# A change to a kernel

A Trainium2 kernel in Tile. Each change is traced through the code before it is run; then its result is given, and at the end why.

## The inputs

From the reference program:

~~~python
D_MODEL = 1024
BATCH = 1
SEQ = 256
DEPTH = 2
HEAD_DIM = 64
NSA_Q_HEADS = 6
NSA_KV_HEADS = 2
NSA_HPG = NSA_Q_HEADS // NSA_KV_HEADS
NSA_WIDTH = NSA_Q_HEADS * HEAD_DIM
N_BRANCH = 3
NSA_KV_COLS = N_BRANCH * 2 * NSA_KV_HEADS * HEAD_DIM
CMP_BLOCK = 32
CMP_STRIDE = 16
CMP_HIDDEN = 64
SEL_BLOCK = 64
SEL_TOP_N = 16
WINDOW = 512
FORCE_SCORE = 1.0e4
GLA_HEADS = 6
GLA_DK = 32
GLA_DV = 64
GLA_WIDTH = GLA_HEADS * GLA_DV
GLA_GATE_RANK = 16
GLA_GATE_NORM = 16.0
GLA_CHUNK = 64
POOL_WINDOWS = (2, 4, 8, 16)
POOL_GROUPS = 4
POOL_GROUP = 64
POOL_WIDTH = POOL_GROUPS * POOL_GROUP
MIX_WIDTH = NSA_WIDTH + GLA_WIDTH + POOL_WIDTH
SPLIT_SIZES = (NSA_WIDTH, NSA_KV_COLS, NSA_Q_HEADS * N_BRANCH,
               GLA_HEADS * GLA_DK, GLA_HEADS * GLA_DK, GLA_WIDTH, GLA_GATE_RANK, GLA_WIDTH,
               POOL_WIDTH)
P_IN = sum(SPLIT_SIZES)
D_FF = 4 * D_MODEL
ROPE_THETA = 500000.0
ROPE_DIM = HEAD_DIM // 4
Q_BLOCK = 128
SEL_Q_BLOCK = 32
LN_EPS = 1e-5
CONV_A = 4
def setup_inputs(seed=0):
    out = dict(first_inputs(seed))
    for name, value in second_inputs(seed + 1).items():
        if name != "x":
            out[name + "_2"] = value
    return out
def setup_inputs(seed=0):
    import zlib
    import numpy as np
    out = dict(_drawn_inputs(seed))
    spreads = {}
    factors = {'gla_b_gate': 8.0,
     'gla_norm_g': 8.0,
     'pool_scale': 8.0,
     'l0_lru_b_a_2': 39.829,
     'l0_lru_b_x_2': 8.0,
     'l0_ffn_conv_b_2': 5.399,
     'l1_ssm_conv_b_2': 7.753,
     'l1_ffn_conv_b_2': 8.0,
     'cmp_pos': 4.088}
    for name, (base, spread) in spreads.items():
        noise = np.random.default_rng([zlib.crc32(name.encode()), seed]).standard_normal(out[name].shape)
        drawn = base * np.exp(spread * noise) if base else spread * noise
        out[name] = __import__('jax').numpy.asarray(drawn.astype(out[name].dtype))
    for name, factor in factors.items():
        out[name] = (out[name] * factor).astype(out[name].dtype)
    return out
~~~

## The kernel

This version passes the check below. Parts that the changes do not touch are left out, as marked.

~~~python
from contextlib import ExitStack
import numpy as np
import concourse.bass as bass
import concourse.tile as tile
from concourse import mybir
F32 = mybir.dt.float32
F32R = mybir.dt.float32r
U32 = mybir.dt.uint32
AF = mybir.ActivationFunctionType
OP = mybir.AluOpType
AX = mybir.AxisListType
PSUM = bass.MemoryType.PSUM
L = 2
D = 1024
T1 = 256
NEG = -1.0e30
# ... lines 17 to 23 stand in the diff
    n = m // (128 * per)
    a = w.reshape(k // 128, 128, n, per, 128)
    return np.ascontiguousarray(a.transpose(2, 1, 3, 0, 4)).reshape(n, 128, -1)
def _row_chunks(w, nk):
    k, m = w.shape
    a = w.reshape(k // (128 * nk), nk, 128, m)
# ... lines 30 to 33 left out
def _w_in_groups():
    q0, kv0, gt0, gq0, gk0, gv0, gl0, og0, pu0 = OFF[:9]
    kv = lambda b, j, g: list(kv0 + ((b * 2 + j) * 2 + g) * 64 + np.arange(64))
# ... lines 37 to 39 left out
    g_q += list(gl0 + np.arange(16))
    g_v = [c for b in (1, 2) for g in range(2) for c in kv(b, 1, g)]
    g_gv = list(gv0 + np.arange(384))
    fm = [c for g in range(2) for c in kv(0, 1, g)]
    for p in range(3):
        fm += list(gq0 + p * 64 + np.arange(64)) + list(gk0 + p * 64 + np.arange(64))
    fm += list(og0 + np.arange(384)) + list(pu0 + np.arange(256))
    return [np.array(g) for g in (g_k, g_q, g_v, g_gv)], np.array(fm)
TM, FMC = _w_in_groups()
TMC = [len(g) for g in TM]
def prep1(i, add, vec):
    x = np.asarray(i["x"])[0]
    add("xT", _row_chunks(x.T, 8)[0])
    for l in range(L):
# ... lines 54 to 69 left out
        c1 = np.asarray(i["cmp_w1"])[l].reshape(2, 16, 128, 64)
        add(f"cw1{l}", np.ascontiguousarray(c1.transpose(2, 0, 1, 3)).reshape(128, 2048))
# ... lines 72 to 88 left out
def consts1(add):
    add("ident", np.eye(128, dtype=np.float32))
    p = np.arange(128)
    add("ones", np.ones((128, 128), np.float32))
    bd = np.zeros((128, 128), np.float32)
    bd[:64, :64] = bd[64:, 64:] = 1.0 / 64
    add("ones64", bd)
# ... lines 96 to 103 stand in the diff
    cs, sn = np.cos(ang.astype(np.float64)), np.sin(ang.astype(np.float64))
    tab = np.concatenate([cs, cs, -sn, sn], 1).astype(np.float32).reshape(2, 128, 32)
    add("rope", np.ascontiguousarray(tab.transpose(1, 0, 2)).reshape(128, 64))
    gm = ((p[:, None] // 64 == p[None] // 64) & (p[:, None] <= p[None])).astype(np.float32)
    add("gmask", gm)
# ... lines 109 to 111 left out
    t = np.arange(256)
    ic = np.stack([np.stack([1.0 / np.minimum(t + 1, w) for w in ws]) for ws in ((2, 4), (8, 16))])
    ic = np.repeat(ic, 64, axis=1)
    add("icnt", np.ascontiguousarray(ic.transpose(1, 0, 2)).astype(np.float32).reshape(128, 512))
def view(ap, off, dims):
    return bass.AP(tensor=ap.tensor, offset=ap.offset + off, ap=[list(ap.ap[0])] + [list(d) for d in dims])
def weights(a):
# ... lines 119 to 121 left out
    for l in range(L):
        tok = lambda n: all_(f"win{l}_{n}", 2 * TMC[n])
        yield from all_(f"winx{l}")
        yield from tok(1)
        yield f"winf{l}", 8, 1024
        yield from tok(0)
        yield f"winf{l}", 0, 1024
        yield from tok(2)
        yield from tok(3)
# ... lines 131 to 150 left out
class Kern:
    def __init__(self, ctx, tc, a, vecs, nvec):
        self.ctx, self.tc, self.nc, self.a, self.vecs = ctx, tc, tc.nc, a, vecs
        E = ctx.enter_context
# ... lines 155 to 162 left out
    def tables(self, name, behind=None):
        with self.tc.issue_after(behind.ins) if behind else ExitStack():
# ... lines 165 to 181 left out
    def bank(self, tag="d"):
        return self.pp.tile([128, 512], F32, tag=tag, bufs=self.BANKS[tag], name=tag)
# ... lines 184 to 202 left out
    def advance(self):
# ... lines 204 to 208 left out
        for s in range(0, n, piece):
# ... lines 210 to 212 left out
            nc.vector.tensor_tensor(l, raw[:, s:s + piece], h, op=OP.subtract)
# ... lines 214 to 216 left out
    def warm(self, n, x, behind=None):
        with self.tc.issue_after(behind.ins) if behind else ExitStack():
# ... lines 219 to 222 left out
        mm = self.nc.tensor.matmul
        mm(out, lhsT=lh, rhs=rh, start=first, stop=False, **kw)
        mm(out, lhsT=lh, rhs=rl, start=False, stop=False, **kw)
        self.pe = mm(out, lhsT=ll, rhs=rh, start=False, stop=last, **kw)
    def split(self, xh, xl, x):
        self.nc.scalar.activation(xh, x, AF.Copy)
        self.nc.vector.tensor_tensor(xl, x, xh, op=OP.subtract)
    def layernorm(self, pool, h, g, b, xh, xl, after=None, nd=7):
        nc = self.nc
        V, A = nc.vector, nc.scalar
# ... lines 233 to 237 left out
        if xh is not None:
            gb = view(self.vec, self.vecs[g], [[1, 8], [8, 2]])
            assert self.vecs[b] == self.vecs[g] + 8
            self.split(*(x[:, :, 256:258] for x in self.X), gb)
        def first(k, y):
            if k == 0:
# ... lines 244 to 247 left out
                V.tensor_tensor(h[:, 0], z0, csb, op=OP.subtract)
# ... lines 249 to 254 left out
        def head():
# ... lines 256 to 259 left out
            V.scalar_tensor_tensor(m2, st[:, 256:512], 1.0 / D, m2, op0=OP.mult, op1=OP.subtract)
# ... lines 261 to 263 left out
            for k in range(3):
                V.tensor_tensor(h[:, k], h[:, k], m, op=OP.subtract)
        def stats(k):
            if xh is not None:
                A.activation(xh[:, k], h[:, k], AF.Copy, scale=self.v(g, k))
                V.scalar_tensor_tensor(xl[:, k], h[:, k], self.v(g, k), xh[:, k], op0=OP.mult, op1=OP.subtract)
# ... lines 270 to 279 left out
            else:
                mm = nc.tensor.matmul
                if k == nd:
                    state["st"] = self.bank()
                    mm(state["st"], lhsT=self.ones, rhs=acc, start=True, stop=False, skip_group_check=True)
                st = state["st"]
                mm(st[:, 0:256], lhsT=self.ones, rhs=h[:, k], start=False, stop=k == 7, skip_group_check=True)
                last = mm(st[:, 256:512], lhsT=self.ones, rhs=sq, start=False, stop=k == 7, skip_group_check=True)
# ... lines 288 to 291 left out
        def finish():
            m, rs = self.mrs
            for k in range(8):
                V.scalar_tensor_tensor(h[:, k], h[:, k], self.v(g, k), rs, op0=OP.mult, op1=OP.mult)
                if xh is not None:
                    A.activation(xh[:, k], h[:, k], AF.Identity, bias=self.v(b, k))
                    V.scalar_tensor_tensor(xl[:, k], h[:, k], self.v(b, k), xh[:, k], op0=OP.add, op1=OP.subtract)
# ... lines 299 to 301 left out
                if k + 3 < 8:
                    V.tensor_tensor(h[:, k + 3], h[:, k + 3], m, op=OP.subtract)
# ... lines 304 to 307 left out
    def gemm_x(self, chunks, normal=False):
        n = 256 if normal else 258
        ps = [self.gbank()[:, :n] for _ in range(4)]
        k = 0
        for c in range(chunks.shape[0]):
            for wh, wl in self.wchunk(chunks[c]):
                for j in range(2):
                    for m in range(4):
                        s = slice(j * 512 + m * 128, j * 512 + m * 128 + 128)
# ... lines 317 to 319 left out
    def normed(self, ps):
        V, A = self.nc.vector, self.nc.scalar
# ... lines 322 to 325 left out
        V.scalar_tensor_tensor(t, m, w[:, 0:1], ps[:, 0:256], op0=OP.mult, op1=OP.subtract)
        V.tensor_tensor(t, t, rs, op=OP.mult)
        return t, w[:, 1:2]
    def first_block(self, h, after, late):
        with ExitStack() as c:
            E, tc = c.enter_context, self.tc
            self.c1 = E(tc.tile_pool(name="c1", bufs=1))
            xh, xl = (x[:, :, 0:256] for x in self.X)
            nc = self.nc
            z = self.c1.tile([128, 6, 128], F32, name="azero")
# ... lines 336 to 343 left out
            self.vec = self.c1.tile([128, self.nvec[0]], F32, name="vec1")
            nc.sync.dma_start(self.vec, self.a["vec1"])
            self.k1 = k
            def consts(*names):
                for n in names:
                    k[n] = self.cload(n, self.c1)
            self.minus = self.c1.tile([128, 128], F32R, name="minus")
            nc.scalar.activation(self.minus, self.ident, AF.Copy, scale=-1.0)
# ... lines 352 to 357 stand in the diff
            for l in range(L):
                with ExitStack() as c2:
                    self.p1 = c2.enter_context(tc.tile_pool(name="p1", bufs=1))
                    self.w1 = c2.enter_context(tc.tile_pool(name="w1", bufs=2))
                    finish = self.mix1(l, h, xh, xl, finish)
                with ExitStack() as c2:
                    self.p1 = c2.enter_context(tc.tile_pool(name="p1f", bufs=1))
                    self.w1 = c2.enter_context(tc.tile_pool(name="w1f", bufs=2))
                    finish = self.ffn1(l, h, xh, xl, after, finish)
            finish()
    def mix1(self, l, h, xh, xl, finish):
        nc, a, p1, w1, k1 = self.nc, self.a, self.p1, self.w1, self.k1
        mm = nc.tensor.matmul
        tr = lambda out, in_: nc.tensor.transpose(out, in_, self.ident[:in_.shape[0], :in_.shape[0]])
        V, A = nc.vector, nc.scalar
        ps = self.gemm_x(a[f"winx{l}"], l == 0)
        if l:
            finish()
        sm = p1.tile([128, 64 + 64 + 256 + 192], F32, name="sml", tag="sml", bufs=1)
        (nc.scalar if l else nc.sync).dma_start(sm, a[f"sm{l}"])
        cw1 = p1.tile([128, 2, 16, 64], F32, name="cw1", tag="cw1", bufs=1)
        cw = lambda eng: eng.dma_start(cw1.rearrange("p a b c -> p (a b c)"), a[f"cw1{l}"])
        rst = p1.tile([64, 768], F32, name="rst", tag="kT")
        if l:
            cw(nc.scalar)
            nc.scalar.dma_start(rst, a["rst"])
        def stage(i):
            if l == 0:
                with self.tc.issue_after(self.dma.ins):
                    self.consts[i]()
                    if i == 0:
                        nc.sync.dma_start(rst, a["rst"])
                    if i == 1:
                        cw(nc.sync)
        w2, pos, pw, wg2 = sm[:, 0:64], sm[:, 64:128], sm[:, 128:384], sm[0:16, 384:576]
        def tok(n, evac, hooks={}):
            C = TMC[n]
            ps = [self.bank("a"), self.bank("a")]
            ap = a[f"win{l}_{n}"]
            nk = 8 // ap.shape[0]
            for i in range(ap.shape[0]):
                pcs = self.wchunk(ap[i], 2 * C)
                for j in range(nk):
                    k = i * nk + j
                    wh, wl = pcs[j // 2]
                    c = slice((j % 2) * C, (j % 2) * C + C)
                    rh, rl = wh[:, c], wl[:, c]
                    for t in range(2):
                        s = slice(t * 128, t * 128 + 128)
                        mm(ps[t][:, :C], lhsT=xh[:, k, s], rhs=rh, start=k == 0, stop=False)
                        mm(ps[t][:, :C], lhsT=xh[:, k, s], rhs=rl, start=False, stop=False)
                        self.pe = mm(ps[t][:, :C], lhsT=xl[:, k, s], rhs=rh, start=False, stop=k == 7)
                    if k in hooks:
                        behind(hooks[k])
            for t in range(2):
                evac(t, ps[t])
        def behind(f, *args):
            with self.tc.issue_after(self.pe.ins):
                return f(*args)
        def fm(n, evac):
            (wh, wl), = self.wchunk(a[f"winf{l}"][n])
            ps = self.mbank()[:, :256]
            for k in range(8):
                s = slice(k * 128, k * 128 + 128)
                self.mm3(ps, wh[:, s], wl[:, s], xh[:, k], xl[:, k], k == 0, k == 7)
            evac(ps)
        def rope(x):
            tab = k1["rope"]
            ra = w1.tile([128, 2, 6, 16], F32, name="ra", tag="ra", bufs=1)
            rb = w1.tile([128, 2, 6, 16], F32, name="rb", tag="rb", bufs=1)
            cosb = view(tab, 0, [[32, 2], [0, 6], [1, 16]])
            sa = view(tab, 16, [[32, 2], [0, 6], [1, 8]])
            sb = view(tab, 24, [[32, 2], [0, 6], [1, 8]])
# ... lines 431 to 434 left out
        def to_T(dst, src):
            for j in range(3):
                b = self.bank()
                for t in range(2):
                    tr(b[:, t * 128:t * 128 + 128], src[:, t, 2 * j:2 * j + 2].rearrange("p a b -> p (a b)"))
                A.activation(dst[:, j], b[:, :256], AF.Copy)
        mh = p1.tile([128, 8, 256], F32R, name="mh", tag="mh")
        ml = p1.tile([128, 8, 256], F32R, name="ml", tag="ml")
        qsb = p1.tile([128, 2, 6, 64], F32, name="qsb", tag="tb")
        gsb = p1.tile([128, 2, 34], F32, name="gsb", tag="gsb")
        qT = p1.tile([128, 3, 256], F32, name="qT", tag="qT")
# ... lines 446 to 448 left out
        gq = p1.tile([64, 3, 256], F32, name="gq", tag="gq")
        gk = p1.tile([64, 3, 256], F32, name="gk", tag="gk")
        def ev_g(p, ps):
            s, b = self.normed(ps) if l else (ps, None)
            for i, t in enumerate((gq, gk)):
                r = slice(i * 64, i * 64 + 64)
# ... lines 455 to 466 left out
        tok(1, ev_q)
# ... lines 468 to 472 left out
        def gates():
            b = self.bank()
            for t in range(2):
                tr(b[0:16, t * 128:t * 128 + 128], gsb[:, t, 18:34])
            A.activation(glT, b[0:16, :256], AF.Copy)
        behind(gates)
        rope(qsb)
        sg = p1.tile([128, 2, 18], F32, name="sg", tag="sg")
        V.tensor_scalar(sg, gsb[:, :, 0:18], -1.0, 80.0, op0=OP.mult, op1=OP.min)
        self.sigm_from_neg(sg, sg)
        pl = p1.tile([128, 2, 256], F32, name="pl", tag="pl")
        ic = k1["icnt"].rearrange("p (a b) -> p a b", a=2)
        def pool(p):
            u = up[:, p]
            s2, s4, s8 = (w1.tile([128, 512], F32, name="P", tag="P", bufs=3) for _ in range(3))
            V.tensor_tensor(s2[:, 2:272], u[:, 2:272], u[:, 1:271], op=OP.add)
            if p == 0:
                lo, hi = s2, s4
                V.tensor_tensor(s4[64:128, 4:272], s2[64:128, 4:272], s2[64:128, 2:270], op=OP.add)
            else:
# ... lines 493 to 496 left out
            V.tensor_tensor(pl[0:64, p], lo[0:64, 16:272], ic[0:64, p], op=OP.mult)
            V.tensor_tensor(pl[64:128, p], hi[64:128, 16:272], ic[64:128, p], op=OP.mult)
            V.tensor_tensor(pl[:, p], pl[:, p], u[:, 16:], op=OP.subtract)
        def pooled():
            for p in range(2):
# ... lines 502 to 505 left out
                self.split(mh[:, p], ml[:, p], t)
        G = []
        def front():
            G.extend(self.gla_front(l, gq, gk, glT, wg2, rst))
            for p in range(2):
                pool(p)
        ksb = p1.tile([128, 2, 6, 64], F32, name="ksb", tag="gos")
        tok(0, lambda t, ps: A.activation(ksb[:, t].rearrange("p a b -> p (a b)"), ps[:, :384], AF.Copy),
            {HOOKS[0]: front, HOOKS[1]: lambda: to_T(qT, qsb), HOOKS[2]: pooled})
        rope(ksb)
# ... lines 516 to 526 stand in the diff
                for par in range(2):
                    for g in range(2):
                        s = slice(g * 64, g * 64 + 64)
                        V.tensor_tensor(tb[j][par * 64:par * 64 + 64, :, g, :],
                                        view(src[s], par, [[2, 16], [16, 15]]),
                                        view(pos[s], j * 32 + par, [[2, 16], [0, 15]]), op=OP.add)
        def hidden():
# ... lines 534 to 536 left out
                    mm(hp[j * 64:j * 64 + 64, 0:30], lhsT=cw1[:, j, i], rhs=tb[j][:, i].rearrange("p a b -> p (a b)"),
                       start=i == 0, stop=i == 15)
            hu = w1.tile([128, 30], F32, name="hu", tag="hu")
            A.activation(hx, hp[:, 0:30], AF.Copy)
            V.tensor_tensor(hu, hx, hx, op=OP.mult)
            V.tensor_scalar(hu, hu, -2.0 * 0.7978845608028654 * 0.044715, -2.0 * 0.7978845608028654, op0=OP.mult, op1=OP.add)
# ... lines 543 to 566 stand in the diff
            og = w1.tile([128, 256], F32, name="og", tag="og")
            fm(4 + p, lambda ps, og=og: A.activation(og, ps, AF.Copy))
            V.tensor_scalar(gs[:, p], og, -1.0, 80.0, op0=OP.mult, op1=OP.min)
            self.sigm_from_neg(gs[:, p], gs[:, p])
            V.scalar_tensor_tensor(gs[:, p], og, self.v(f"ng{l}", p), gs[:, p], op0=OP.mult, op1=OP.mult)
            V.tensor_tensor(gs[:, p], gs[:, p], gos[:, p], op=OP.mult)
            self.split(mh[:, 2 + p], ml[:, 2 + p], gs[:, p])
        first, shift, add, stats, finish = self.layernorm(self.nrm, h, f"ln1_g{l}", f"ln1_b{l}", xh, xl, nd=6)
# ... lines 575 to 577 left out
        self.gemm(a[f"wouta{l}"], 5, 2, mh[:, 0:5], ml[:, 0:5], first, shift)
        self.gemm(a[f"woutb{l}"], 3, 4, mh[:, 5:8], ml[:, 5:8], last, bank=self.gbank)
        return finish
    def gemm(self, chunks, nk, per, xh, xl, sink, shift=None, N=256, bank=None):
        pp = max(d for d in range(1, per + 1) if per % d == 0 and d * nk <= 8)
        m = 0
        for c in range(chunks.shape[0]):
            for wh, wl in self.wchunk(chunks[c], pp * nk * 128):
                for i in range(pp):
                    o = (bank or self.mbank)()[:, :N]
                    for k in range(nk):
                        s = slice((i * nk + k) * 128, (i * nk + k) * 128 + 128)
# ... lines 590 to 594 left out
    def ffn1(self, l, h, xh, xl, after, finish):
        nc, a, p1, w1 = self.nc, self.a, self.p1, self.w1
        V, A = nc.vector, nc.scalar
# ... lines 598 to 612 left out
        first, shift, add, stats, finish = self.layernorm(self.nrm, h, f"ln2_g{l}", f"ln2_b{l}", *nxt)
        for m in range(8):
            o = self.gbank()[:, :256]
            for half in range(2):
                pcs = self.wchunk(a[f"wdn{l}"][m * 2 + half])
                for j in range(16):
                    k = half * 16 + j
                    wh, wl = pcs[j // 8]
                    s = slice((j % 8) * 128, (j % 8) * 128 + 128)
# ... lines 622 to 624 left out
            first(m, o)
            stats(m)
        return finish
    def sigm_from_neg(self, out, nx):
        A = self.nc.scalar
# ... lines 630 to 636 stand in the diff
        nm = self.k1["nmask"]
# ... lines 638 to 670 stand in the diff
                    gp = slice(g * 64, g * 64 + 64)
                    sp = self.bank("a")
                    P = w1.tile([128, 512], F32, name="P", tag="P", bufs=3)
                    m = w1.tile([128, 2], F32, name="m2", tag="m2", bufs=4)
                    sm = w1.tile([128, 2], F32, name="s2", tag="s2", bufs=4)
                    for b in range(2):
                        mm(sp[:, b * W:b * W + W], lhsT=qT[gp, h, q], rhs=kT[gp, 1 + b, 0:W], start=True, stop=True)
                    for b in range(2):
                        c = slice(b * W, b * W + W)
                        V.tensor_tensor_reduce(P[:, c], sp[:, c], nm[:, 128 * t:128 * t + W], scale=-0.125, scalar=3.0e38,
                                               op0=OP.add, op1=OP.min, accum_out=m[:, b:b + 1])
                        A.activation(P[:, c], P[:, c], AF.Exp, scale=-1.0, bias=m[:, b:b + 1], accum_out=sm[:, b:b + 1])
                    V.reciprocal(sm, sm)
                    V.tensor_tensor(sm, sm, view(sg, t * 18 + 6 + s, [[6, 2]]), op=OP.mult)
                    for b in range(2):
                        V.tensor_scalar(P[:, b * W:b * W + W], P[:, b * W:b * W + W], sm[:, b:b + 1], None, op0=OP.mult)
                    nb = 2 * (t + 1)
                    pt = self.bank("b")
                    for j in range(nb):
                        tr(pt[:, j * 128:j * 128 + 128], P[:, j * 128:j * 128 + 128])
                    PT = p1.tile([128, 512], F32, name="PT", tag=("gq", "gk")[g])
                    A.activation(PT[:, :2 * W], pt[:, :2 * W], AF.Copy)
                    oo = o[gp, h * 128:h * 128 + 128]
                    for j in range(nb):
                        b, kb = j // (t + 1), j % (t + 1)
                        mm(oo, lhsT=vsb[:, kb, b * 128 + g * 64:b * 128 + g * 64 + 64], rhs=PT[:, j * 128:j * 128 + 128],
                           start=False, stop=j == nb - 1, skip_group_check=True)
            ov = o[:, 0:384].rearrange("p (h q) -> p h q", h=3)
            self.split(mh[:, 5:8, q], ml[:, 5:8, q], ov)
    def gla_front(self, l, gq, gk, glT, wg2, rst):
        nc, p1, w1, k1 = self.nc, self.p1, self.w1, self.k1
        mm, V, A = nc.tensor.matmul, nc.vector, nc.scalar
# ... lines 703 to 713 left out
        A.activation(y, y, AF.Exp, scale=-1.0)
        A.activation(y, y, AF.Ln, bias=1.0)
        V.scalar_tensor_tensor(x, x, 0.0, y, op0=OP.min, op1=OP.subtract)
        V.tensor_tensor_scan(f(y), rst, f(x), 0.0, op0=OP.mult, op1=OP.add)
        A.activation(e, y, AF.Exp, scale=1.0 / 16)
        V.tensor_copy(dc, view(e, 63, [[256, 3], [64, 4]]))
        V.scalar_tensor_tensor(e, gq, 32.0 ** -0.5, e, op0=OP.mult, op1=OP.mult)
        A.activation(x, y, AF.Exp, scale=-1.0 / 16)
        V.tensor_tensor(x, gk, x, op=OP.mult)
        ke = gq
        V.tensor_tensor(ke.rearrange("p a (c t) -> p (a c) t", t=64), view(y, 63, [[64, 12], [0, 64]]),
                        y.rearrange("p a (c t) -> p (a c) t", t=64), op=OP.subtract)
        A.activation(ke, ke, AF.Exp, scale=1.0 / 16)
        V.tensor_tensor(ke, gk, ke, op=OP.mult)
        return e, x, kt, dc
    def gla_ends(self, ke, G):
        b = self.bank()
        for t in range(2):
            for p in range(3):
                self.nc.tensor.transpose(b[:, t * 192 + p * 64:t * 192 + p * 64 + 64], ke[:, p, t * 128:t * 128 + 128],
                                         self.ident[0:64, 0:64])
        self.nc.scalar.activation(G[2].rearrange("p a t -> p (a t)"), b[:, 0:384], AF.Copy)
    def gla_back(self, l, G, gv, gos):
        nc, p1, w1, k1 = self.nc, self.p1, self.w1, self.k1
        mm, V, A = nc.tensor.matmul, nc.vector, nc.scalar
        qd, ki, kt, dc = G
        S = self.S
        for n in range(3):
            b = self.bank()
            r = slice((n % 2) * 64, (n % 2) * 64 + 64)
# ... lines 744 to 746 left out
            for i in range(2):
                d = slice(i * 32, i * 32 + 32)
# ... lines 749 to 752 left out
                else:
                    V.tensor_tensor(o, S[d, n - 1, :, i * 64:i * 64 + 64], view(dc[d], n, [[4, 3], [0, 64]]), op=OP.mult)
                    V.tensor_tensor(o, o, ds, op=OP.add)
        for t in range(2):
            q = slice(t * 128, t * 128 + 128)
            az = self.asb
            for e in range(2):
                b = self.bank()
                r = slice(e * 32, e * 32 + 32)
                for p in range(3):
                    mm(b[:, p * 128:p * 128 + 128], lhsT=ki[r, p, q], rhs=qd[r, p, q], start=True, stop=True)
                V.copy_predicated(az[:, e:6:2], view(k1["gmask"], 0, [[0, 3], [1, 128]]).bitcast(U32),
                                  b[:, 0:384].rearrange("p (a t) -> p a t", a=3))
            o = self.bank()
            for p in range(3):
                c = slice(p * 128, p * 128 + 128)
                for i in range(2):
                    h = 2 * p + i
                    mm(o[i * 64:i * 64 + 64, c], lhsT=gv[:, t, h * 64:h * 64 + 64], rhs=az[:, h], start=True, stop=False,
                       skip_group_check=True)
                for ch in range(2):
                    n = 2 * t + ch
                    if n:
                        mm(o[:, p * 128 + ch * 64:p * 128 + ch * 64 + 64], lhsT=S[:, n - 1, p], rhs=qd[:, p, n * 64:n * 64 + 64],
                           start=False, stop=ch == 1, skip_group_check=True)
# ... lines 778 to 783 left out
            mm(b[:, 0:384], lhsT=self.k1["ones64"], rhs=sf, start=True, stop=True)
# ... lines 785 to 790 left out
def prep2(i, add, vec):
    g = lambda n: np.asarray(i[n + "_2"])
    add("metaT", _row_chunks(g("meta_tokens").T, 8)[0])
    for l in range(2):
        for n in ("mix_pre_norm", "mix_post_norm", "ffn_pre_norm", "ffn_post_norm"):
            vec(f"{n}{l}", _cols(g(f"l{l}_{n}")))
        cw, cb = g(f"l{l}_ffn_conv_w"), g(f"l{l}_ffn_conv_b")
        for j in range(3):
            vec(f"fcw{j}{l}", _cols(cw[j]))
        vec(f"fcb{l}", _cols(cb))
# ... lines 801 to 808 left out
    cols = np.concatenate([512 + np.arange(512), 1024 + np.arange(1024), 3072 + np.arange(256), q])
# ... lines 810 to 828 left out
    o = [np.repeat(np.arange(6144, 6176)[None], 4, 0).ravel()]
# ... lines 830 to 832 left out
    o += [np.arange(x, x + 128) for x in order]
# ... lines 834 to 845 left out
def consts2(add):
    p = np.arange(128)[:, None]
    n = np.arange(16)[None]
    a = np.arange(128)[None]
    neg = lambda ok, dist: np.where(ok, -dist, NEG)
# ... lines 851 to 865 left out
class Kern2(Kern):
    def run(self, out):
        nc, a, tc = self.nc, self.a, self.tc
        E = self.ctx.enter_context
# ... lines 870 to 883 left out
        def late():
# ... lines 885 to 887 left out
        after, done = self.prenorm(h, lambda k: v2[:, w + k:w + k + 1], 0)
        self.first_block(x, after, late)
# ... lines 890 to 892 left out
        for l in range(2):
# ... lines 894 to 896 left out
            with ExitStack() as c2:
                self.p1 = c2.enter_context(tc.tile_pool(name=f"mx{l}", bufs=1))
                self.w1 = c2.enter_context(tc.tile_pool(name=f"mw{l}", bufs=2))
# ... lines 900 to 905 left out
            with ExitStack() as c2:
                self.p1 = c2.enter_context(tc.tile_pool(name=f"ff{l}", bufs=1))
                self.w1 = c2.enter_context(tc.tile_pool(name=f"fw{l}", bufs=2))
# ... lines 909 to 937 left out
    def prenorm(self, h, w, lo):
# ... lines 939 to 941 left out
        def after(k):
            x = h[:, k, lo:]
            nc.scalar.activation(self.X[0][:, k, lo:], x, AF.Copy, scale=w(k))
            nc.vector.scalar_tensor_tensor(self.X[1][:, k, lo:], x, w(k), self.X[0][:, k, lo:], op0=OP.mult, op1=OP.subtract)
# ... lines 946 to 963 left out
        def feed(k, ps, first=True, last=True):
# ... lines 965 to 982 left out
    def gemm_k(self, chunks, M, x, banks):
        nk = 8 // chunks.shape[0]
        for k in range(8):
# ... lines 986 to 989 left out
            for m, ps in enumerate(banks):
                s = slice((k % per) * M + m * 128, (k % per) * M + m * 128 + 128)
                self.mm3(ps, wh[:, s], wl[:, s], x[0][:, k], x[1][:, k], k == 0, k == 7)
    def ffn2(self, l, h, rs, lo, lo2, feed):
        nc, a, p1, w1 = self.nc, self.a, self.p1, self.w1
        V, A = nc.vector, nc.scalar
        N, N2 = T2 - lo, T2 - lo2
        sh = N - N2
        X = [x[:, :, lo:] for x in self.X]
        z = [p1.tile([128, 8, T2], F32R, name=f"fz{i}") for i in range(2)]
        Z = [x[:, :, lo:] for x in z]
# ... lines 1001 to 1022 left out
        ps = [self.gbank()[:, :N] for _ in range(4)]
# ... lines 1024 to 1027 left out
        for j in range(2, NF):
# ... lines 1029 to 1032 left out
            for wh, wl in self.wchunk(a[f"fupb{l}"][j - 2]):
                o.append(self.gbank()[:, :N])
                for k in range(8):
                    s = slice(k * 128, k * 128 + 128)
# ... lines 1037 to 1041 left out
        for m in range(8):
# ... lines 1043 to 1051 left out
            for (wh, wl), ks in seq:
                for j, k in enumerate(ks):
                    s = slice(j * 128, j * 128 + 128)
# ... lines 1055 to 1057 left out
    def gemm8(self, chunks, xh, xl, N, sink, bank=None):
        m = 0
        for c in range(chunks.shape[0]):
            for wh, wl in self.wchunk(chunks[c]):
                o = (bank or self.mbank)()[:, :N]
                for k in range(8):
                    s = slice(k * 128, k * 128 + 128)
# ... lines 1065 to 1067 left out
    def conv4(self, y, o, pre, t):
        self.nc.scalar.activation(y, o, AF.Identity, scale=self.v(f"{pre}cw3", t), bias=self.v(f"{pre}cb", t))
# ... lines 1070 to 1072 left out
    def softplus(self, x, tmp):
        nc = self.nc
        V, A = nc.vector, nc.scalar
        e, w, ln = (tmp[:, i] for i in range(3))
        A.activation(e, x, AF.Abs)
        A.activation(e, e, AF.Exp, scale=-1.0)
        V.tensor_scalar(w, e, 1.0, None, op0=OP.add)
        last = A.activation(ln, w, AF.Ln)
        V.scalar_tensor_tensor(w, w, -1.0, e, op0=OP.add, op1=OP.subtract)
        V.tensor_tensor(ln, ln, w, op=OP.subtract)
        V.scalar_tensor_tensor(x, x, 0.0, ln, op0=OP.max, op1=OP.add)
        return last
    def griffin(self, h, rs, feed):
        nc, a, p1, w1 = self.nc, self.a, self.p1, self.w1
        V, A, mm = nc.vector, nc.scalar, nc.tensor.matmul
        X = self.X
        Z = [p1.tile([128, 8, T2], F32R, name=f"az{i}") for i in range(2)]
# ... lines 1090 to 1094 left out
        tr = p1.tile([128, 8, T2], F32, name="ltr", tag="ltr")
        tt = p1.tile([128, 8, T2], F32, name="ltt")
        ps = [self.bank(t)[:, :T2] for t in ("a", "a", "b", "c")]
# ... lines 1098 to 1119 left out
        def lru_gates(k):
            ti = w1.tile([128, T2], F32, name="lti", tag="ll1", bufs=3)
            for j, dst in ((0, tr[:, k]), (1, ti)):
# ... lines 1123 to 1127 left out
            return A.activation(tt[:, k], tr[:, k], AF.Tanh, scale=sp[:, k:k + 1], bias=sp[:, k:k + 1])
        def lru(k):
# ... lines 1130 to 1132 left out
            V.tensor_tensor(l1, tt[:, k], l1, op=OP.subtract)
            A.activation(l1, l1, AF.Exp, scale=0.5)
            V.tensor_tensor(l1, l1, xc[:, k], op=OP.mult)
            A.activation(tr[:, k], tr[:, k], AF.Exp, scale=sp[:, k:k + 1], bias=sp[:, k:k + 1])
            V.tensor_tensor_scan(l1, tr[:, k], l1, 0.0, op0=OP.mult, op1=OP.add)
# ... lines 1138 to 1143 left out
        kT = p1.tile([128, T2], F32, name="akT")
        vT = p1.tile([128, T2], F32, name="avT")
        qT = p1.tile([128, 8, T2], F32, name="aqT")
        vA = p1.tile([128, 2, 128], F32, name="avA")
        vM = p1.tile([16, 128], F32, name="avM")
        def ev_qkv(m, o):
            if m == 0:
                A.activation(kT[:, 0:128], o[:, 144:272], AF.Copy)
                A.activation(kT[:, 128:256], o[:, 16:144], AF.Copy)
                A.activation(kT[:, 256:272], o[:, 0:16], AF.Copy)
# ... lines 1154 to 1161 left out
            else:
                A.activation(qT[:, m - 2], o, AF.Copy, scale=slope[:, 18 + m - 2:19 + m - 2])
# ... lines 1164 to 1172 left out
        V.tensor_copy(qM, qT[:, :, 0:16])
        def softmax(P, m, hs, nsk, scales):
            n = P.shape[1]
            V.tensor_tensor(m[:, 0, :n], m[:, 0, :n], hs, op=OP.mult)
            V.tensor_tensor(m[:, 0, :n], m[:, 0, :n], nsk, op=OP.min)
            V.tensor_tensor(m[:, 1, :n], m[:, 0, :n], nsk, op=OP.subtract)
            A.activation(m[:, 1, :n], m[:, 1, :n], AF.Exp)
            for i in range(n):
                A.activation(P[:, i], P[:, i], AF.Exp, scale=scales[i], bias=m[:, 0, i:i + 1],
# ... lines 1182 to 1184 left out
        def scores(P, sc, b, m):
            V.tensor_tensor_reduce(P, sc, b, scale=-0.125, scalar=3.0e38, op0=OP.add, op1=OP.min, accum_out=m)
        def attend(blk, kv, hb):
            W = 272 if blk else 144
# ... lines 1189 to 1191 left out
            kp = slice(kv * 64, kv * 64 + 64)
            P = p1.tile([128, 4, T2], F32, name="aP", tag=("az0", "az1")[kv])[:, :, :W]
            m = w1.tile([128, 3, 4], F32, name="am", tag="am")
            h0 = kv * 8 + hb * 4
            for i in range(4):
                sc = self.bank("a")
                mm(sc[:, :W], lhsT=qT[kp, hb * 4 + i, q0:q0 + 128], rhs=kT[kp, k0:272], start=True, stop=True)
                scores(P[:, i], sc[:, :W], bt, m[:, 0, i:i + 1])
            softmax(P, m, slope[:, h0:h0 + 4], ns[:, h0:h0 + 4], [-s for s in SLOPES[h0:h0 + 4]])
            nb = 2 if blk else 1
            for i in range(4):
                V.tensor_scalar(P[:, i], P[:, i], m[:, 2, i:i + 1], None, op0=OP.mult)
# ... lines 1204 to 1206 left out
            for i in range(4):
                nc.tensor.transpose(pm[0:16, i * 128:i * 128 + 128], P[:, i, 128 * nb:128 * nb + 16], self.ident)
            A.activation(PM, pm[0:16], AF.Copy)
            per = 2 if blk else 4
            for i0 in range(0, 4, per):
                pt = self.bank("b")
                for i in range(per):
                    for j in range(nb):
                        c = (i * nb + j) * 128
                        nc.tensor.transpose(pt[:, c:c + 128], P[:, i0 + i, j * 128:j * 128 + 128], self.ident)
# ... lines 1217 to 1219 left out
            mm(o[kp], lhsT=vM[:, kp], rhs=PM, start=True, stop=False, skip_group_check=True)
            for i in range(4):
                for j in range(nb):
                    vv = vA[:, (1 - j) if blk else 0, kp]
                    mm(o[kp, i * 128:i * 128 + 128], lhsT=vv, rhs=PT[:, i, j], start=False, stop=j == nb - 1,
                       skip_group_check=True)
            ov = o[kp].rearrange("p (a t) -> p a t", a=4)
            s = slice(hb * 4, hb * 4 + 4)
            self.split(yb[0][kp, s, q0:q0 + 128], yb[1][kp, s, q0:q0 + 128], ov)
        def attend_meta(kv):
            kp = slice(kv * 64, kv * 64 + 64)
            sc = self.bank("a")
            mm(sc[:, 0:16], lhsT=qM[kp].rearrange("p a b -> p (a b)"), rhs=kT[kp, 256:272], start=True, stop=True)
            P = w1.tile([128, 1, 16], F32, name="aPq", tag="aPq")
            m = w1.tile([128, 3, 4], F32, name="am", tag="am")
            scores(P[:, 0], sc[:, 0:16], bias[:, 416:432], m[:, 0, 0:1])
            softmax(P, m, slope[:, 16 + kv:17 + kv], ns[:, 16 + kv:17 + kv], [slope[:, 26 + kv:27 + kv]])
            V.tensor_scalar(P[:, 0], P[:, 0], m[:, 2, 0:1], None, op0=OP.mult)
            pt = self.bank("b")
            nc.tensor.transpose(pt[0:16, 0:128], P[:, 0], self.ident)
# ... lines 1240 to 1254 left out
    def mamba(self, h, rs, feed):
        nc, a, p1, w1 = self.nc, self.a, self.p1, self.w1
        V, A, mm, tr = nc.vector, nc.scalar, nc.tensor.matmul, nc.tensor.transpose
        X = self.X
        Z = [p1.tile([128, 8, T2], F32R, name=f"sz{i}") for i in range(2)]
# ... lines 1260 to 1264 left out
        mh = [X, Z]
# ... lines 1266 to 1271 left out
        V.tensor_tensor(dt, g0[0], rs, op=OP.mult)
        A.activation(dt, dt, AF.Identity, bias=self.v("dtb"))
# ... lines 1274 to 1276 left out
        V.tensor_scalar(da, dt, na, None, op0=OP.mult)
        V.tensor_tensor_scan(cs, rst, da, 0.0, op0=OP.mult, op1=OP.add)
# ... lines 1279 to 1281 left out
        V.tensor_copy(lc, view(cs[0:32], 15, [[128, 2]]))
# ... lines 1283 to 1285 left out
        cT = p1.tile([128, 2, 64], F32, name="scT")
        c0 = p1.tile([16, 64], F32, name="sc0")
        b = self.bank("b")
        for c in range(2):
            tr(b[:, c * 64:c * 64 + 64], cs[0:64, 16 + 128 * c:144 + 128 * c], self.ident[0:64, 0:64])
        tr(b[0:16, 128:192], cs[0:64, 0:16], self.ident[0:64, 0:64])
        A.activation(cT.rearrange("p a b -> p (a b)"), b[:, 0:128], AF.Copy)
# ... lines 1293 to 1299 left out
        V.tensor_tensor(w0, last[0:16, :, 0], c0[:, 0:32], op=OP.subtract)
        V.tensor_tensor(wc, last[:, :, 1], cT[:, 0, 0:32], op=OP.subtract)
# ... lines 1302 to 1313 left out
        def ends():
# ... lines 1315 to 1318 left out
            V.tensor_tensor(wc, wc, cT[:, 0, 32:64], op=OP.mult)
        def decays(g):
# ... lines 1321 to 1325 left out
            with self.tc.issue_after(self.last.ins if g == 1 else self.silus[-1].ins):
# ... lines 1327 to 1333 left out
                W = w1.tile([128, 2, 4, 128], F32, name="sW", tag="sW")
                W0 = w1.tile([16, 4, 16], F32, name="sW0", tag="sW0")
                for c in range(2):
                    for i in range(4):
                        A.activation(W[:, c, i], csb[:, i, 16 + 128 * c:144 + 128 * c], AF.Relu, scale=-1.0,
                                     bias=cT[:, c, 4 * g + i:4 * g + i + 1])
                V.tensor_tensor(W0, csb[0:16, :, 0:16], view(c0, 4 * g, [[1, 4], [0, 16]]), op=OP.subtract)
# ... lines 1341 to 1389 left out
        def ssd(g, B, C, x, zz, yb, W, W0, e2):
            cb = self.bank("b")
            for c in range(2):
                s = slice(16 + 128 * c, 144 + 128 * c)
                mm(cb[:, c * 128:c * 128 + 128], lhsT=B[:, s], rhs=C[:, s], start=True, stop=True)
            mm(cb[0:16, 256:272], lhsT=B[:, 0:16], rhs=C[:, 0:16], start=True, stop=True)
            cm = w1.tile([128, 272], F32, name="scm", tag="scm", bufs=1)
            V.tensor_tensor(cm[:, 0:256].rearrange("p (c l) -> p c l", c=2), cb[:, 0:256].rearrange("p (c l) -> p c l", c=2),
                            view(tri, 0, [[0, 2], [1, 128]]), op=OP.mult)
            V.tensor_tensor(cm[0:16, 256:272], cb[0:16, 256:272], tri[0:16, 0:16], op=OP.mult)
            V.tensor_tensor(W, W, view(cm, 0, [[128, 2], [0, 4], [1, 128]]), op=OP.mult)
            V.tensor_tensor(W0, W0, view(cm[0:16], 256, [[0, 4], [1, 16]]), op=OP.mult)
# ... lines 1402 to 1496 left out
    for prep, consts, name in ((prep1, consts1, "vec1"), (prep2, consts2, "vec2")):
# ... lines 1498 to 1523 left out
~~~

## The check

Each version is built for the chip and then run in the instruction-level simulator with its race detector on. The run must end, and the outputs must be finite and agree with the reference within bounds. A version can fail by a data race, a semaphore race, a deadlock, NaN or inf, wrong values, a read of memory that it has not written, or a refusal by the build. The simulator fills memory that was never written with NaN and refuses most reads of bytes that still belong to an earlier tile. Tile gives a tile its slot at its first write; tiles of one tag take their slots in the order in which the code first writes them, while other ready work may be reordered; a deadlock over slots is found when the kernel is built. The race detector takes semaphore waits and drains, with what follows from them, as order. Queue order serves between TensorE's matmuls and transposes, except in the row-tile case below; on another engine it does not order a compute instruction's write after an earlier compute instruction's read, whatever the distance. It also counts as data races, when nothing orders them, two engines on one PSUM bank and 32-partition quadrant, reads included; two matmuls from different row tiles of one tiling mode into one bank and quadrant; and two Pool instructions in which different Q7 cores both read or both write the same 16 partitions, the cores being counted from each operand's start partition. A wait on an engine's compute instruction covers its earlier compute instructions. Most reads of SBUF or PSUM bytes last written under another tensor's name are refused, padding included.

## Change 1, to the kernel above

~~~diff
--- before.py
+++ after.py
@@ -17,7 +17,7 @@
 ALPHA = float(4.0 ** 0.25)
 LN_EPS = 1e-5
 WARM = 12
-HOOKS = 1, 4, 6, 1, 6, 3
+HOOKS = 1, 5, 7, 2, 7, 4, 4
 EPS = 1e-6
 def _fm_chunks(w, per):
     k, m = w.shape
@@ -96,8 +96,8 @@
     j = np.arange(256)
     m1 = np.where(j[None] <= 128 + p[:, None], 0, NEG)
     m0 = np.where(p[None] <= p[:, None], 0, NEG)
-    n = np.arange(15)
-    c = [np.where(16 * n[None] + 31 <= t0 + p[:, None], 0, NEG) for t0 in (0, 128)]
+    n = np.arange(16)
+    c = [np.where((n[None] < 15) & (16 * n[None] + 31 <= t0 + p[:, None]), 0, NEG) for t0 in (0, 128)]
     add("nmask", np.concatenate([m0, m1, c[0], c[1]], 1).astype(np.float32))
     inv = (np.float32(500000.0) ** (-np.arange(8, dtype=np.float32) * np.float32(2.0) / np.float32(16))).astype(np.float32)
     ang = (np.arange(256, dtype=np.float32)[:, None] * inv[None]).astype(np.float32)
@@ -352,6 +352,10 @@
             self.consts = [lambda: consts("rope", "icnt"), lambda: consts("ones64", "nmask", "gmask"), late]
             self.S = self.c1.tile([64, 3, 3, 128], F32, name="S")
             nc.gpsimd.memset(self.S, 0.0)
+            self.kcb = self.c1.tile([128, 32], F32, name="kcb")
+            nc.gpsimd.memset(self.kcb, 0.0)
+            self.hxz = self.c1.tile([128, 2, 96], F32, name="hxz")
+            nc.gpsimd.memset(self.hxz, 0.0)
             self.upad = self.c1.tile([128, 2, 272], F32, name="upad")
             nc.gpsimd.memset(self.upad, 0.0)
             finish = None
@@ -516,11 +520,9 @@
         kT = p1.tile([128, 3, 256], F32, name="kT", tag="kT")
         vcT = p1.tile([128, 256], F32, name="vcT", tag="vcT")
         fm(0, lambda ps: A.activation(vcT, ps, AF.Copy))
-        behind(self.gla_ends, gq, G)
         tb = [p1.tile([128, 16, 2, 15], F32, name=f"tb{j}", tag=f"tb{j}") for j in range(2)]
         hx = w1.tile([128, 30], F32, name="hx", tag="hx")
-        kc = p1.tile([128, 15], F32, name="kc", tag="kc")
-        vc = p1.tile([15, 128], F32, name="vc", tag="vc")
+        vc = p1.tile([96, 128], F32, name="vc", tag="vc")
         def blocks():
             to_T(kT, ksb)
             for j, src in enumerate((kT[:, 0], vcT)):
@@ -543,24 +545,26 @@
             V.tensor_tensor(hu, hu, hx, op=OP.mult)
             V.tensor_scalar(hu, hu, 80.0, None, op0=OP.min)
             self.sigm_from_neg(hu, hu)
-            V.tensor_tensor(hx, hx, hu, op=OP.mult)
+            V.tensor_tensor(hx[0:64], hx[0:64], hu[0:64], op=OP.mult)
+            for g in range(2):
+                b = lambda x: view(x[64:128], g * 15, [[0, 3], [1, 15]])
+                V.tensor_tensor(view(self.hxz[64:128], g * 96 + g * 16, [[32, 3], [1, 15]]), b(hx), b(hu), op=OP.mult)
         def compressed():
             cb = self.bank()
             for g in range(2):
                 mm(cb[g * 64:g * 64 + 64, 0:15], lhsT=w2[0:64], rhs=hx[0:64, g * 15:g * 15 + 15], start=True, stop=True)
             vb = self.bank()
             for g in range(2):
-                mm(vb[0:15, g * 64:g * 64 + 64], lhsT=hx[64:128, g * 15:g * 15 + 15], rhs=w2[64:128],
-                   start=True, stop=True)
-            A.activation(kc, cb[:, 0:15], AF.Copy)
-            A.activation(vc, vb[0:15, 0:128], AF.Copy)
+                mm(vb[0:96, g * 64:g * 64 + 64], lhsT=self.hxz[64:128, g], rhs=w2[64:128], start=True, stop=True)
+                A.activation(self.kcb[g * 64:g * 64 + 64, g * 16:g * 16 + 15], cb[g * 64:g * 64 + 64, 0:15], AF.Copy)
+            A.activation(vc, vb[0:96, 0:128], AF.Copy)
         vsb = p1.tile([128, 2, 256], F32, name="vsb", tag="vsb")
-        tok(2, lambda t, ps: A.activation(vsb[:, t], ps[:, :256], AF.Copy), {HOOKS[3]: blocks, HOOKS[4]: hidden})
+        tok(2, lambda t, ps: A.activation(vsb[:, t], ps[:, :256], AF.Copy), {HOOKS[3]: blocks, HOOKS[4]: hidden, HOOKS[6]: lambda: self.gla_ends(gq, G)})
         gv = p1.tile([128, 2, 384], F32, name="gv", tag="tb")
         tok(3, lambda t, ps: A.activation(gv[:, t], ps[:, :384], AF.Copy), {HOOKS[5]: compressed})
         gos = p1.tile([128, 3, 256], F32, name="gos", tag="gos")
         self.gla_back(l, G, gv, gos)
-        self.nsa(l, qT, kT, kc, vsb, vc, sg, mh, ml)
+        self.nsa(l, qT, kT, vsb, vc, sg, mh, ml)
         big = p1.tile([128, 2048], F32, name="big", tag="cw1")
         gs = big[:, 0:768].rearrange("p (a t) -> p a t", a=3)
         for p in range(3):
@@ -630,7 +634,7 @@
         A.activation(out, nx, AF.Exp)
         A.activation(out, out, AF.Ln, bias=1.0)
         A.activation(out, out, AF.Exp, scale=-1.0)
-    def nsa(self, l, qT, kT, kc, vsb, vc, sg, mh, ml):
+    def nsa(self, l, qT, kT, vsb, vc, sg, mh, ml):
         nc, p1, w1 = self.nc, self.p1, self.w1
         mm, V, A = nc.tensor.matmul, nc.vector, nc.scalar
         tr = lambda out, in_: nc.tensor.transpose(out, in_, self.ident)
@@ -638,33 +642,30 @@
         for t in range(2):
             W = 128 * (t + 1)
             q = slice(t * 128, t * 128 + 128)
-            P = w1.tile([128, 6, 15], F32, name="pc", tag="pc")
-            for g in range(2):
-                sc = self.bank()
-                for h in range(3):
-                    mm(sc[:, h * 16:h * 16 + 15], lhsT=qT[g * 64:g * 64 + 64, h, q], rhs=kc[g * 64:g * 64 + 64],
-                       start=True, stop=True)
-                V.scalar_tensor_tensor(P[:, g:6:2], sc[:, 0:48].rearrange("p (s n) -> p s n", n=16)[:, :, 0:15], 0.125,
-                                       view(nm, 384 + 15 * t, [[0, 3], [1, 15]]), op0=OP.mult, op1=OP.add)
+            P = w1.tile([128, 6, 16], F32, name="pc", tag="pc")
+            sc = self.bank()
+            for h in range(3):
+                mm(sc[:, h * 32:h * 32 + 32], lhsT=qT[:, h, q], rhs=self.kcb, start=True, stop=True)
+            V.scalar_tensor_tensor(P, sc[:, 0:96].rearrange("p (s n) -> p s n", n=16), 0.125,
+                                   view(nm, 384 + 16 * t, [[0, 6], [1, 16]]), op0=OP.mult, op1=OP.add)
             m = w1.tile([128, 6], F32, name="cm", tag="cm")
             V.tensor_reduce(m, P, axis=AX.X, op=OP.max)
             V.tensor_scalar(m, m, -1.0e25, None, op0=OP.max)
-            V.tensor_tensor(P, P, view(m, 0, [[1, 6], [0, 15]]), op=OP.subtract)
+            V.tensor_tensor(P, P, view(m, 0, [[1, 6], [0, 16]]), op=OP.subtract)
             A.activation(P, P, AF.Exp)
             V.tensor_reduce(m, P, axis=AX.X, op=OP.add)
             V.tensor_scalar(m, m, 1e-30, None, op0=OP.max)
             V.reciprocal(m, m)
             V.tensor_tensor(m, m, sg[:, t, 0:6], op=OP.mult)
-            V.tensor_tensor(P, P, view(m, 0, [[1, 6], [0, 15]]), op=OP.mult)
+            V.tensor_tensor(P, P, view(m, 0, [[1, 6], [0, 16]]), op=OP.mult)
             o = self.bank("c")
-            for g in range(2):
-                ct = self.bank()
-                for h in range(3):
-                    tr(ct[0:15, h * 128:h * 128 + 128], P[:, 2 * h + g])
-                cT = w1.tile([15, 384], F32, name="cT", tag="cT", bufs=1)
-                A.activation(cT, ct[0:15, 0:384], AF.Copy)
-                mm(o[g * 64:g * 64 + 64, 0:384], lhsT=vc[:, g * 64:g * 64 + 64], rhs=cT, start=True, stop=False,
-                   skip_group_check=True)
+            ct = self.bank()
+            tr(ct[0:96, 0:128], P.rearrange("p s n -> p (s n)"))
+            cT = w1.tile([96, 128], F32, name="cT", tag="cT", bufs=1)
+            A.activation(cT, ct[0:96, 0:128], AF.Copy)
+            for h in range(3):
+                r = slice(h * 32, h * 32 + 32)
+                mm(o[:, h * 128:h * 128 + 128], lhsT=vc[r], rhs=cT[r], start=h == 0, stop=False, skip_group_check=True)
             for h in range(3):
                 for g in range(2):
                     s = 2 * h + g
~~~

### Trace

1. The hunks, in order.
- `HOOKS` becomes `1, 5, 7, 2, 7, 4, 4`: hook positions move and a seventh appears.
- `nmask`: the two compressed masks go from 15 to 16 columns, column 15 masked; width 128+256+16+16 = 416.
- `first_block`: new `kcb` [128,32] and `hxz` [128,2,96] in pool `c1`, zeroed on GpSimd.
- `mix1`: `behind(self.gla_ends, gq, G)` removed; `kc` removed; `vc` grows to [96,128].
- `hidden`: the upper half of `hx*hu` is written into `hxz`, three copies per group. `compressed`: `vb[0:96]` from `hxz`; `kcb` filled from `cb`. `gla_ends` becomes hook `HOOKS[6]` of `tok(2)`.
- `nsa` loses `kc`.
- Compressed branch: `P` [128,6,16]; one `sc` bank with K=128 matmuls; one transpose into `ct[0:96]`; `cT` [96,128]; three matmuls with K=32 into `o = self.bank("c")`.

2. Hooks. `tok(0)` has keys 1, 5, 7 (front, `to_T(qT)`, pooled). `tok(2)` has keys 2 (blocks), 7 (hidden), 4 (`gla_ends`), all distinct, so no dict entry is lost. `tok(3)` has key 4 (compressed), after hidden. `gla_ends` needs `G`, filled by `front` in `tok(0)`, and precedes `gla_back`, which reads `kt`. `gla_ends` reads `gq` (tag "gq"); the next tile of that tag is `PT` in `nsa`, written later. `kT` shares tag "kT" with `rst`, whose reader is the scan in `front`, earlier than `blocks`. No slot cycle appears. Hook 7 runs inside the loop at k=7, before `evac`, and uses `self.bank()` tag "d" or the left-out `hp`, while the two "a" banks stay held; the allocation of `hp` is left out.

3. Mask offsets. `c[0]` starts at 384, `c[1]` at 400; the read is `view(nm, 384 + 16 * t, [[0, 6], [1, 16]])`: t=0 columns 384..399, t=1 columns 400..415, inside 416. The window masks `nm[:, 128 * t:128 * t + W]` end at 128 and 384, unchanged.

4. `hxz`. Offset `g * 96 + g * 16`, dims `[[32, 3], [1, 15]]`. For g=0: columns 0..14, 32..46, 64..78 of block 0. For g=1: start 112, so block 1 columns 16..30, 48..62, 80..94; last flat index 112+64+14 = 190 < 192. Both inputs `b(hx)` and `b(hu)` start at partition 64, the same quadrant. The remaining columns keep the memset zeros, written under the name `hxz` before any read. Layer 1 overwrites the same columns, and Tile tracks that write against layer 0's matmul reads.

5. `vb`. `lhsT=self.hxz[64:128, g]` is [64,96], `rhs=w2[64:128]` is [64,64], both starting at partition 64; output [96,64] at `vb[0:96, g*64:g*64+64]`. Row h*32+g*16+n of column block g holds the compressed value n of group g, other rows are zero. Both matmuls use the same row tile (64..127), so queue order serves. The second `start=True` clears bits, not data, and nothing accumulates. `vc` copies all of [0:96, 0:128], all written.

6. `kcb`. Rows g*64..g*64+63, columns g*16..g*16+14 come from `cb[g*64:g*64+64, 0:15]`, written by the loop above. The ScalarE reads of `cb` follow both writes to it in program order, and Tile orders two engines on one bank. Off-diagonal blocks and columns 15 and 31 stay zero.

7. Scores. `mm(sc[:, h*32:h*32+32], lhsT=qT[:, h, q], rhs=self.kcb)`: column h*32+g*16+n is head (h,g) against block n, since the other group's rows of `kcb` are zero there. Slot s = 2h+g matches `sg[:, t, 0:6]` and the old `P[:, 2*h+g]`. All are K=128, one row tile. Column 15 gives 0*0.125 + NEG; the max is floored at -1e25, so exp of about -1e30 is 0. Rows with no visible block give sum 0, floored to 1e-30, reciprocal 1e30, times 0: finite.

8. Transpose. `P` flattened is [128,96]; output `ct[0:96, 0:128]`; row s*16+n = h*32+g*16+n, matching `vc`. `cT` is fully written before use.

9. The three output matmuls, by hand:
`mm(o[:, h*128:h*128+128], lhsT=vc[r], rhs=cT[r], start=h == 0, stop=False, skip_group_check=True)`
- h=0: operands on partitions 0..31, output `o[0:128, 0:128]`.
- h=1: operands on partitions 32..63, output `o[0:128, 128:256]`.
- h=2: operands on partitions 64..95, output `o[0:128, 256:384]`.
Flags first: h=0 has M=128, so it clears the bits of the bank on all four quadrants. The Trainium skill, "PSUM — Partial Sum Buffer", states that a matmul without `first_mm` overwrites where the bit is clear, so h=1 and h=2 overwrite their own columns and set the bits. The later `oo` matmuls with `start=False` then add. The values are right if the three are ordered.

10. Are they ordered? The Trainium skill, "TensorE: Matmul & The Clock Gate", states that the row tile comes from the partition where `lhsT` and `rhs` start. That gives row positions 0, 32 and 64, each with K=32 and M=128: three row tiles of one tiling mode. `o` is one [128,512] fp32 tile, one 2 KiB bank, and each matmul writes all four quadrants. The PSUM page says that different row tiles may not access one bank at the same time and that software must synchronise them; disjoint columns do not help. The check counts exactly this case as a data race and excludes row tiles from queue order. The three are issued back to back on TensorE. They share the inputs `vc` and `cT`, so the wait on ScalarE's `cT` copy falls before h=0 and orders nothing between h=0 and h=1. No printed line puts a wait or drain between them, and Tile gives two TensorE instructions queue order only. The removed version used `vc[:, ...]` and `cT` from partition 0 for both groups, one row tile, with outputs in different quadrants. The conflict is new and is met at l=0, t=0, between h=0 and h=1.

11. The rest. The following `oo` matmuls are K=128, another tiling mode, and come after waits on `PT` copies. The `sc` matmuls of g=0 and g=1 formerly needed separate banks; the new form removes that need. SBUF growth is 128 + 768 bytes in `c1`, a few bytes for `nmask` and `pc`, while `cT` shrinks from 1536 to 512 bytes; the total cannot be formed from the printed lines. PSUM requests for tag "d" fall in number. The two new memsets are writes by the same Q7 cores to their own partitions.

12. Weighing. Indices, masks, zero fill and accumulate flags all close. A refusal for space is possible but not shown. The fault in step 10 is certain on every schedule and lies in the first layer's `nsa`. The forecast is a data race: three K=32 row tiles writing bank "c" in the same quadrants without a wait.

Verdict before the run: it fails with a data race (chance of passing: 6 in 100).

### Result

The version failed with a data race.

~~~text
PsumBankConflict: PSUM bank conflict (core 0): PE WRITE(c_937) and the earlier PE WRITE(c_937) both use PSUM bank 7, partitions 0-31, and nothing orders them: the earlier instruction is PE instruction #530 and engine PE is only synchronized with PE instructions through #523. PSUM collision: two Tensor Engine matmuls from different row tiles (stationary operands at SBUF partitions 0 and 32, tiling mode 32x128) write the same PSUM bank quadrant (partitions 0-127 and 0-127) without ordering. The PE array runs different row tiles of one tiling mode concurrently; on trn2 this is NRT error 1004 (PSUM_COLLISION) at 4 or more fp32 columns per matmul and silently wrong sums at 1-2 columns.
Prior Instruction I-942 :  PE Matmult wait:S[Activation_49]>=109 out=[dt.float32@c_937_set:[[512, 128], [1, 128]]] in=[dt.float32@cT_940_set:[[128, 32], [1, 128]], dt.float32@vc_612_set:[[128, 32], [1, 128]]] start_tensor_calc=True stop_tensor_calc=False tile_size=(32, 128) tile_position=(0, 0) 
Current Instruction I-943 :  PE Matmult out=[dt.float32@c_937_set+128:[[512, 128], [1, 128]]] in=[dt.float32@cT_940_set+4096:[[128, 32], [1, 128]], dt.float32@vc_612_set+4096:[[128, 32], [1, 128]]] start_tensor_calc=False stop_tensor_calc=False tile_size=(32, 128) tile_position=(32, 0) 
~~~

## Trying a fix

Step 10 found this fault: I-942 and I-943 are its h=0 and h=1 matmuls, row tiles at partitions 0 and 32, both writing c_937 in bank 7. Starting every operand at partition 0 supplies one row tile; one matmul over all heads needs no order.

~~~diff
--- before.py
+++ after.py
@@ -661,10 +661,9 @@
             o = self.bank("c")
             ct = self.bank()
-            tr(ct[0:96, 0:128], P.rearrange("p s n -> p (s n)"))
-            cT = w1.tile([96, 128], F32, name="cT", tag="cT", bufs=1)
-            A.activation(cT, ct[0:96, 0:128], AF.Copy)
             for h in range(3):
-                r = slice(h * 32, h * 32 + 32)
-                mm(o[:, h * 128:h * 128 + 128], lhsT=vc[r], rhs=cT[r], start=h == 0, stop=False, skip_group_check=True)
+                tr(ct[0:32, h * 128:h * 128 + 128], P[:, 2 * h:2 * h + 2].rearrange("p s n -> p (s n)"))
+            cT = w1.tile([32, 384], F32, name="cT", tag="P", bufs=3)
+            A.activation(cT, ct[0:32, 0:384], AF.Copy)
+            mm(o[:, 0:384], lhsT=vc[0:32], rhs=cT, start=True, stop=False, skip_group_check=True)
             for h in range(3):
                 for g in range(2):
~~~

Each transpose puts one head's two groups on rows 0 to 31, matching `vc[0:32]`; one K=32 matmul fills columns 0 to 383 of `o`, so no second row tile remains. `cT` needs 1536 bytes but borrows a 2048-byte slot of tag "P", whose earlier tiles are read earlier in the code, so no space grows. Remaining risk: a later race or wrong value hidden by the first stop. A pass is likely. Chance of passing: 85 in 100.

The patched version passed the check.

The pass confirms that one row tile in place of three ends the conflict, and that no hidden fault followed in the simulator; the patched version was not run on a chip. The patch cures the fault. It gives up the single transpose for three, and `cT` now competes with `P` for slots. Rows 32 to 95 of `vc` are left unread, so they could be trimmed together with the second and third copies in `hxz` that fill them; the `vb` matmuls still read those copies.

## Why change 1 failed

The deciding rule is the Trainium skill's, "PSUM — Partial Sum Buffer": different row tiles may not use one bank at once, and software must synchronise them. The kernel before the change was protected because `vc` and `cT` started at partition 0 for both groups, which is one row tile, and the two outputs lay in different quadrants.

A chip would meet the fault too: the PSUM page measures error 1004 from 4 fp32 columns per matmul, and these have 128.

The trace in hindsight. Steps 9 and 10 decided it and hold: one bank, three row positions, and a ScalarE wait only before h=0. Step 2 left the allocation of `hp` to left-out lines, and step 11 could not form the SBUF total. The failing version was built and simulated, so neither a slot deadlock nor a refusal for space came first. The patched version keeps the hooks, the masks, `kcb`, `hxz` and the lines that fill `vc`, so its pass supports steps 2 to 7 in the simulator, with steps 4 and 5 borne out only for the 32 rows of `vc` that are still read. It replaces the single transpose of step 8, and step 9's flag argument for three separate matmuls was not run to a result.

To carry over. When a change makes matmul operands start at different row tile positions, check whether row tiles of one tiling mode write the same PSUM bank and quadrant without a wait or drain that orders them. Disjoint columns and TensorE queue order do not separate them.
